# A change to a kernel

A Trainium2 kernel in Tile. Each change is traced through the code before it is run; then its result is given, and at the end why.

## The inputs

From the reference program:

~~~python
D_MODEL = 1024
BATCH = 1
SEQ = 256
DEPTH = 2
DEC_BATCH = 1
DEC_SEQ = 32
PAST_LEN = 512
CHUNK = 64
N_MIXERS = 2
N_A_LAYERS = (DEPTH + 1) // 2
N_B_LAYERS = DEPTH // 2
LRU_WIDTH = D_MODEL
LRU_HEADS = 8
LRU_BLOCK = LRU_WIDTH // LRU_HEADS
LRU_CONV_WIDTH = 4
LRU_C = 8.0
CF_CONV_WIDTH = 31
PEER_HEADS = 8
PEER_NKEYS = 128
PEER_NEXPERTS = PEER_NKEYS * PEER_NKEYS
PEER_DK = 256
PEER_TOPK = 16
PEER_BLOCK = 256
EPS = 1e-6
kernel_name = "hybrid_rglru_conformer_peer_stream"
_first_inputs = setup_inputs
_narrow_inputs = setup_inputs
~~~

The reference program's inputs, by name, type and shape:

~~~text
x_prompt: float32 [1, 256, 1024]
x_sample: float32 [1, 32, 1024]
c_prompt: float32 [1, 1024]
c_sample: float32 [1, 1024]
state_lru_h: float32 [1, 1, 1024]
state_lru_conv: float32 [1, 1, 3, 1024]
state_dwconv: float32 [1, 1, 30, 1024]
ada_w: float32 [2, 1024, 6144]
ada_b: float32 [2, 6144]
norm_mix: float32 [2, 1024]
norm_ffn: float32 [2, 1024]
norm_final: float32 [1024]
lru_w_in: float32 [1, 1024, 2048]
lru_b_in: float32 [1, 2048]
lru_conv_w: float32 [1, 4, 1024]
lru_conv_b: float32 [1, 1024]
lru_gate_a_w: float32 [1, 8, 128, 128]
lru_gate_a_b: float32 [1, 1024]
lru_gate_x_w: float32 [1, 8, 128, 128]
lru_gate_x_b: float32 [1, 1024]
lru_lambda: float32 [1, 1024]
lru_w_out: float32 [1, 1024, 1024]
lru_b_out: float32 [1, 1024]
cf_w_pw1: float32 [1, 1024, 2048]
cf_b_pw1: float32 [1, 2048]
cf_dw_w: float32 [1, 31, 1024]
cf_dw_b: float32 [1, 1024]
cf_ln_g: float32 [1, 1024]
cf_ln_b: float32 [1, 1024]
cf_w_pw2: float32 [1, 1024, 1024]
cf_b_pw2: float32 [1, 1024]
peer_w_q: float32 [2, 1024, 2048]
peer_k1: float32 [2, 128, 128]
peer_k2: float32 [2, 128, 128]
peer_u: float32 [2, 16384, 1024]
peer_v: float32 [2, 16384, 1024]
~~~

## The kernel

This version passes the check below. Parts that the changes do not touch are left out, as marked.

~~~python
import math
from contextlib import ExitStack
import concourse.bass as bass
import concourse.tile as tile
from concourse import mybir
from concourse.masks import make_identity
from concourse._compat import with_exitstack
F32 = mybir.dt.float32
F32R = mybir.dt.float32r
I32 = mybir.dt.int32
U32 = mybir.dt.uint32
AF = mybir.ActivationFunctionType
# ... lines 13 to 16 left out
P = 128
# ... lines 18 to 22 left out
NE = 16384
# ... lines 24 to 26 left out
ET = NE // P
# ... lines 28 to 34 left out
BIG = ET * NP
NB = 2
@with_exitstack
def trunk_kernel(ctx: ExitStack, tc: tile.TileContext, I: dict, O: list):
# ... lines 39 to 41 left out
    const = ctx.enter_context(tc.tile_pool(name="const", bufs=1))
    bigp = ctx.enter_context(tc.tile_pool(name="bigp", bufs=1))
    strm = ctx.enter_context(tc.tile_pool(name="strm", bufs=2))
    work = ctx.enter_context(tc.tile_pool(name="work", bufs=2))
    psA = ctx.enter_context(tc.tile_pool(name="psA", bufs=4, space=PSUM))
    psB = ctx.enter_context(tc.tile_pool(name="psB", bufs=4, space=PSUM))
    drp = ctx.enter_context(tc.tile_pool(name="drp", bufs=1, space=DRAM))
# ... lines 49 to 70 left out
    G.iota(iota, [[1, P]], base=0, channel_multiplier=0, allow_small_or_imprecise_dtypes=True)
    offs = const.tile([P, TOPK], F32, name="offs")
    for i in range(TOPK):
        G.memset(offs[:, i:i + 1], float(OFF[i]))
    dmask = const.tile([P, 32], F32, name="dmask")
    V.tensor_tensor(dmask, ident[:, 0:32], ident[:, 32:64], op=ALU.add)
    V.tensor_tensor(dmask, dmask, ident[:, 64:96], op=ALU.add)
    V.tensor_tensor(dmask, dmask, ident[:, 96:128], op=ALU.add)
    vec_items = []
    vcol = {}
    def vec(name, ap, rows):
        vcol[name] = sum(r for _, _, r in vec_items)
        vec_items.append((name, ap, rows))
    def flat(name):
        ap = I[name]
        return ap.rearrange(" ".join("abcdef"[:len(ap.shape)]) + " -> (" + " ".join("abcdef"[:len(ap.shape)]) + ")")
    def fvec(name, lo=0, n=None, key=None):
        ap = flat(name)
        n = ap.shape[0] if n is None else n
        vec(key or name, ap[lo:lo + n].rearrange("(r p) -> r p", p=P), n // P)
    fvec("c_prompt")
    fvec("c_sample")
    fvec("norm_mix")
    fvec("ada_b")
    for n in ("lru_b_in", "lru_conv_w", "lru_conv_b", "lru_gate_a_b", "lru_gate_x_b", "lru_lambda", "lru_b_out",
              "state_lru_h", "state_lru_conv", "norm_ffn", "norm_final", "cf_b_pw1", "cf_dw_b", "cf_ln_g", "cf_ln_b",
              "cf_b_pw2"):
        fvec(n)
    nrows = sum(r for _, _, r in vec_items)
    nvt = -(-nrows // P)
    vecT = const.tile([P, nvt * P], F32, name="vecT")
    vec_rows = {}
    def load_vec(b, eng):
        rt = vec_rows[b] = scr[:, 2048 + b * P:2048 + (b + 1) * P]
        if nrows < (b + 1) * P:
            V.memset(rt, 0.0)
        r0 = 0
        for name, ap, rows in vec_items:
            lo, hi = max(r0, b * P), min(r0 + rows, (b + 1) * P)
            if lo < hi:
                eng.dma_start(rt[lo - b * P:hi - b * P], ap[lo - r0:hi - r0])
            r0 += rows
    def finish_vec(b):
        pt = bank()
        TE.transpose(pt[:, :P], vec_rows[b], ident)
        V.tensor_copy(vecT[:, b * P:(b + 1) * P], pt[:, :P])
    def vc(name, j=0, n=1):
        return vecT[:, vcol[name] + j:vcol[name] + j + n]
    GRP = ((0, 0, NP), (1, NP, T))
    def v8(off, w=T):
# ... lines 121 to 127 stand in the diff
            self.extra = []
            self.post_first = False
    class Thread:
        def __init__(self, ops, group=None):
            self.ops, self.pos, self.last, self.step, self.group = ops, 0, None, -1, group
    items = []
    threads = []
    budget = {"V": 0.0, "S": 0.0, "G": 0.0}
    CAP = {"V": 2.6, "S": 2.6, "G": 2.0}
    rate = {"next": 0}
    def run_threads(n):
        started = {}
        for th in list(threads):
            if th.group is not None:
                k = started.get(th.group[0], 0)
                if k >= th.group[1]:
                    continue
                started[th.group[0]] = k + 1
            while th.pos < len(th.ops):
                op = th.ops[th.pos]
                eng, cost, fn = op[:3]
                if eng == "R":
                    if n < rate["next"]:
                        break
                    rate["next"] = max(rate["next"], n) + cost
                    th.pos += 1
                    continue
                if eng == "C":
                    if not fn():
                        break
                    th.pos += 1
                    continue
                hop = op[3] if len(op) > 3 else (0 if eng == th.last or th.last is None else 1)
                if n < th.step + hop:
                    break
                if eng in budget:
                    if budget[eng] < min(cost, CAP[eng]):
                        break
                    budget[eng] -= cost
                else:
                    for e in budget:
                        budget[e] += cost
                fn()
                th.last, th.step = eng, n
                th.pos += 1
            if th.pos == len(th.ops):
                threads.remove(th)
                if th.group is not None:
                    started[th.group[0]] -= 1
    def drain_threads():
        while threads:
            for e in budget:
                budget[e] = 1e9
            run_threads(drain_threads.n)
            drain_threads.n += 8
        for e in budget:
            budget[e] = 0.0
        rate["next"] = 0
    drain_threads.n = 1 << 30
    def run_stream():
        N = len(items)
        rings, first = {}, {}
        for k, main in enumerate(items):
            for it in [main] + main.extra:
                rings.setdefault(it.ring, []).append(it)
                first.setdefault(it.ring, k)
        def load_next(ring):
            if rings[ring]:
                rings[ring].pop(0).load()
        def stage(k, what):
            if not 0 <= k < N:
                return
            it = items[k]
            f = getattr(it, what)
            if f is not None:
                f()
            last = "prep" if it.prep is not None else "split" if it.split is not None else "pe"
            if what == last:
                load_next(it.ring)
            for e in it.extra:
                f = getattr(e, what)
                if f is not None:
# ... lines 210 to 225 stand in the diff
            if not 0 <= n < N:
                continue
            stage(n, "pe")
            it = items[n]
            for e, u in zip("VSG", it.use):
                budget[e] = min(CAP[e], budget[e] + it.tpe + sum(x.tpe for x in it.extra) - u)
# ... lines 232 to 238 stand in the diff
    def mm3(ps, w, a, n):
        k = 0
        for wi, ais in ((0, (0, 1)), (1, (0,))):
            for c in range(C):
                for ai in ais:
# ... lines 244 to 256 stand in the diff
                    nc.sync.dma_start(r3[32 * q:32 * q + 32],
                                      col[q * 256:(q + 1) * 256].rearrange("(b d) f -> d b f", d=32))
            else:
                nc.sync.dma_start(r3, col.rearrange("(c p) f -> p c f", p=P))
        def split():
            st["w"] = split_w(st["raw"], pool)
# ... lines 263 to 270 stand in the diff
    ring_pos = {}
    def ada_unit(l, u, ring, pre=None, now=False):
        st = {}
        out = []
        for k in range(C):
            pos = ring_pos[ring[0]] = ring_pos.get(ring[0], -1) + 1
            def load(k=k, pos=pos):
                st[k] = bview(ring[1] + pos % ring[2] * 1024, 1024)
                nc.sync.dma_start(st[k], I["ada_w"][l, k * P:(k + 1) * P, u * D:(u + 1) * D])
            def pe(k=k):
                if k == 0:
                    st["ps"] = bank(True)
                for j in range(2):
                    g = k % 2 * 2 + j
                    TE.matmul(st["ps"][32 * g:32 * g + 32, :], scT[:, k, :], st[k][:, j * 512:(j + 1) * 512],
                              start=(k < 2), stop=(k >= C - 2))
            out.append(Item(load, pe, tpe=0.5, ring=(ring[0], ring[2]), pre=pre if k == 0 else None))
        def tr(m):
            def f():
                TE.transpose(st["ps"][:, m * P:(m + 1) * P], st["row", m % 2], ident)
            return f
        def cp(m):
            def f():
                row = st["row", m % 2] = work.tile([P, P], F32, tag="vrow", name="arow")
                S.copy(row, st["ps"][:, m * P:(m + 1) * P])
            return f
        def fin():
            src = st["ps"].rearrange("p (m r h w) -> p r h m w", m=4, r=2, h=2)
            b = vc("ada_b", l * 48 + u * 8, 8).rearrange("p (h m) -> p h m", h=2)
            for g in range(2):
                dst = adaT[l][:, g, u * 8:(u + 1) * 8].rearrange("p (h m) -> p h m", h=2)
                V.tensor_tensor(dst, src[:, 0, :, :, g], b, op=ALU.add)
                V.tensor_tensor(dst, src[:, 1, :, :, g], dst, op=ALU.add)
        def post():
            if now:
                for m in range(4):
                    cp(m)()
                    tr(m)()
                fin()
            else:
                threads.append(Thread([("S", 0.2, cp(0)), ("S", 0.2, cp(1)), ("P", 0.15, tr(0)), ("P", 0.15, tr(1)),
                                       ("S", 0.2, cp(2)), ("S", 0.2, cp(3)), ("P", 0.15, tr(2)), ("P", 0.15, tr(3)),
                                       ("V", 0.4, fin)]))
        out[-1].post = post
        return out
    def ada(l, g, which, c):
        return adaT[l][:, g, which * 8 + c:which * 8 + c + 1]
    def ada8(l, g, which):
        return adaT[l][:, g, which * 8:which * 8 + 8]
    def sq_mm(ps, src8, sq8, c):
# ... lines 321 to 330 left out
        ps = bank()
# ... lines 332 to 335 left out
    def mod_scale(l, gname, sc):
        for g, lo, hi in GRP:
            V.scalar_tensor_tensor(modA[:, g], ada8(l, g, sc), 1.0, vc(gname, l * C, C), op0=ALU.add, op1=ALU.mult)
    def sample_mod(l, x8, r, out8, sh, lo=NP):
        bc = [P, C, NS]
        o = out8[:, :, lo:lo + NS]
# ... lines 342 to 344 left out
    def split_hi(src8, c, lo=0, hi=T):
        S.copy(rnd8[0][:, c, lo:hi], src8[:, c, lo:hi])
    def split_lo(src8, c, lo=0, hi=T):
        V.tensor_tensor(rnd8[1][:, c, lo:hi], src8[:, c, lo:hi], rnd8[0][:, c, lo:hi].bitcast(F32), op=ALU.subtract)
# ... lines 349 to 361 left out
    def to_blocks(fn, dst8, src8, c, lo, hi):
        q, bh = c // 2, c % 2
        for b4 in range(4):
            i0 = slice(32 * b4, 32 * b4 + 32)
            fn(dst8[32 * q:32 * q + 32, 4 * bh + b4, lo:hi], src8[i0, c, lo:hi], b4, i0)
    shp = const.tile([P, 2, C], F32, name="shp")
    def residual(l, x8, tmp8, xm8, ps, c, which, bname, stat):
        for g, lo, hi in GRP:
            V.tensor_scalar(tmp8[:, c, lo:hi], ps[:, lo:hi], vc(bname, c), ada(l, g, which, c),
# ... lines 371 to 406 left out
    eidx = work.tile([P, NS], U32, name="eidx", bufs=1)
    gsel = work.tile([P, NS], F32, name="gsel", bufs=1)
    zs = work.tile([P, NS], F32, name="zs", bufs=1)
    smx = work.tile([P, 2 * HEADS + 2], F32, name="smx", bufs=1)
    gz = big.rearrange("p (i t) -> p i t", t=NP)
    HK = HEADS * TOPK
    def peer_items(l, st, x8, sq8, hT8, hp8, rep8, ada_list):
# ... lines 414 to 417 left out
        def keys():
            kr = [scr[:, 3072 + i * P:3072 + (i + 1) * P] for i in range(2)]
            pt = {}
            def load():
                for i, n in enumerate(("peer_k1", "peer_k2")):
                    nc.sync.dma_start(kr[i], I[n][l])
# ... lines 424 to 427 left out
            return Thread([("D", 0, load), ("P", 0.2, tr, 4),
                           ("V", 0.3, lambda: V.tensor_copy(kT.rearrange("p n k -> p (n k)"), pt[0][:, :2 * P]))])
        st["keys"] = keys
        def begin():
# ... lines 432 to 436 left out
            def lo(b):
# ... lines 438 to 443 left out
            staggered((0, scale), (1, hi), (2, lo))
# ... lines 445 to 486 left out
        def wq_post(h, half):
            def post(ps):
                k = 2 * h + half
                q = scr[:, 1152 + half * T:1152 + (half + 1) * T]
                sc = scr[:, 1728 + half * 256:1728 + half * 256 + 256].rearrange("p (a k) -> p a k", a=2)
                S.copy(q, ps[:, :T])
                def scores():
                    pt = st["sc", k] = bank()
                    for tt in range(2):
                        TE.matmul(pt[:, tt * P:(tt + 1) * P], q[:, tt * P:(tt + 1) * P], kT[:, half],
                                  start=True, stop=True)
                    if k == 0:
                        st["ss"] = bank(True)
                    j = h // 2
                    o = (half * 2 + h % 2) * P
                    TE.matmul(st["ss"][32 * j:32 * j + 32, o:o + P], q[:, NP:T], kT[:, half], start=True, stop=True)
                def ev():
                    S.copy(sc.rearrange("p a k -> p (a k)"), st.pop(("sc", k))[:, :2 * P])
                def top():
                    top16(*[(vals[half][:, tt * HEADS + h], idxs[half][:, tt * HEADS + h], sc[:, tt])
                            for tt in range(2)])
                ops = [("P", 0.7, scores), ("S", 0.35, ev), ("V", 1.4, top)]
                if k == 15:
                    ops += [("S", 0.5, lambda: S.copy(ssc.rearrange("p i h k -> p (i h k)"), st.pop("ss")))]
                    for i in range(2):
                        ops.append(("V", 1.4, lambda i=i: top16(
                            *[(vals[i][:, 2 * HEADS + hl], idxs[i][:, 2 * HEADS + hl], ssc[:, i, hl])
                              for hl in range(2)])))
                    ops.append(("V", 0, start_select))
                threads.append(Thread(ops))
            return post
        def select_ops():
# ... lines 519 to 608 left out
            def ev(tt):
                def f():
                    pt = st.pop(("slot", tt))
# ... lines 612 to 624 left out
        def gate_ops(g):
# ... lines 626 to 650 left out
            def ev():
# ... lines 652 to 656 left out
                if nz < ET:
# ... lines 658 to 671 left out
        def z_item(i):
            s = {}
            def load():
                s["raw"] = raw_tile()
                r3 = s["raw"].rearrange("p (e d) -> p e d", e=4)
                rows = U[l, i * P:(i + 1) * P]
                for q in range(4):
                    nc.sync.dma_start(r3[32 * q:32 * q + 32],
                                      rows[:, q * 256:(q + 1) * 256].rearrange("(eb ee) d -> ee eb d", eb=4))
            def prep():
                s["ut"] = strm.tile([P, 1024], F32, tag="ut", name="ut", bufs=2)
                V.transpose(s["ut"].rearrange("p (b e n) -> p e b n", b=8, e=4),
                            s["raw"].rearrange("p (e b n) -> p e b n", e=4, b=8))
            def split():
                pool_lo = lo_on_pool(i)
                it.use = (1.5, 1.3, 2.4) if pool_lo else (2.6, 1.3, 0)
                s["w"] = split_w(s["ut"], pool_lo)
# ... lines 689 to 692 left out
            def post():
                ps = st["zb"].rearrange("p (i t) -> p i t", i=2)
                nt = st["nt"]
                dst = gz[:, i - 1:i + 1, :]
                if nt < NP:
                    S.activation(dst[:, :, nt:], ps[:, :, nt:], AF.Gelu_apprx_tanh)
                if nt:
                    S.activation(ps[:, :, :nt], ps[:, :, :nt], AF.Gelu_apprx_tanh)
                    V.tensor_tensor(dst[:, :, :nt], ps[:, :, :nt], dst[:, :, :nt], op=ALU.mult)
                st["nz"] = i + 1
            it = Item(load, pe, prep=prep, split=split, post=post if i % 2 else None, tpe=2.9)
            return it
        hs_v = scr[:, 2 * D:3 * D]
        lz = scr[:, 2 * D:3 * D].rearrange("p (s t) -> p s t", s=NS)
        fin = {}
        def s_up(s):
            gt = scr[:, (s % 2) * D:(s % 2 + 1) * D]
            def ga():
                if s == 0:
                    nc.sync.dma_start(hs_v, hsave)
                G.indirect_dma_start(out=gt, out_offset=None, in_=Uf,
                                     in_offset=bass.IndirectOffsetOnAxis(ap=eidx[:, s:s + 1], axis=0))
            def dot():
                V.scalar_tensor_tensor(gt, gt, 1.0, hs_v, op0=ALU.mult, op1=ALU.mult, accum_out=zs[:, s:s + 1])
            ops = [("R", 1.6, None), ("G", 0.1, ga), ("V", 1.3, dot, 2)]
            if s == NS - 1:
                def act():
                    S.activation(zs, zs, AF.Gelu_apprx_tanh)
                def mid():
                    V.tensor_tensor(zs, zs, gsel, op=ALU.mult)
                    V.tensor_tensor(lz, dmask.unsqueeze(1).to_broadcast([P, NS, NS]),
                                    zs.unsqueeze(2).to_broadcast([P, NS, NS]), op=ALU.mult)
                    for j in range(NS):
                        threads.append(Thread(s_down(j), group=("down%d" % l, 2)))
                ops += [("S", 0.2, act, 2), ("V", 1.4, mid, 2)]
            return ops
        def s_down(s):
            gt = scr[:, (s % 2) * D:(s % 2 + 1) * D]
            def ga():
                G.indirect_dma_start(out=gt, out_offset=None, in_=Vf,
                                     in_offset=bass.IndirectOffsetOnAxis(ap=eidx[:, s:s + 1], axis=0))
            def mm():
                if s == 0:
                    st["sps"] = bank()
                for half in range(2):
                    g = 2 * (s % 2) + half
                    TE.matmul(st["sps"][32 * g:32 * g + 32, :], lz[:, s], gt[:, half * 512:(half + 1) * 512],
                              start=(s < 2), stop=(s >= NS - 2))
            ops = [("R", 1.6, None), ("G", 0.1, ga), ("P", 0.9, mm, 3)]
            if s == NS - 1:
                ops += fin["sample"]
            return ops
        acc = [[None, None], [None, None]]
        wsp = {}
# ... lines 747 to 753 stand in the diff
                    assert st["nt"] == NP
                if i % 2 == 0 and i:
                    split_gz()
                s["w"] = split_w(s["raw"])
            def split_gz():
                o = (i // 2 % 4) * 2 * NP
                w = wsp[i // 2] = [r[:, o:o + 2 * NP] for r in rnd]
                src = gz[:, i:i + 2, :].rearrange("p i t -> p (i t)")
                S.copy(w[0], src)
                V.tensor_tensor(w[1], src, w[0].bitcast(F32), op=ALU.subtract)
            def pe():
                if i == 0:
                    for tt in range(2):
                        for half in range(2):
                            acc[tt][half] = bank(True)
                w = wsp[i // 2]
                order = [(b, aa, tt) for b, aa in ((0, (0, 1)), (1, (0,))) for tt in range(2)]
                if i == ET - 1:
                    order.sort(key=lambda o: o[2])
                for b, aa, tt in order:
                    if True:
                        c0 = (i % 2) * NP + tt * P
                        for a in aa:
# ... lines 777 to 783 stand in the diff
            z = z_item(i)
            if i == 0:
                z.pre = begin
            out.append(z)
            if 1 <= i <= HEADS:
                for half in range(2):
                    out.append(dense_item(I["peer_w_q"][l], 2 * i - 2 + half, wq_post(i - 1, half), perm=True,
                                          pool=True))
            elif i:
# ... lines 793 to 800 stand in the diff
        sq, r = scr[:, 0:C * NS].rearrange("p (c t) -> p c t", c=C), scr[:, C * NS:(C + 1) * NS]
        def ev():
            S.copy(tm, st["sps"])
        def tr():
            s["pt"] = bank()
            for c in range(4):
                TE.transpose(s["pt"][:, c * P:(c + 1) * P], tm[:, c * P:(c + 1) * P], ident)
        def up():
            red = scr[:, 3328:3328 + 256].rearrange("p (c h t) -> p c h t", c=4, h=2)
            src = s["pt"].rearrange("p (c b h t) -> p c b h t", c=4, b=2, h=2)
            V.tensor_copy(red, src[:, :, 0])
            V.tensor_tensor(red, red, src[:, :, 1], op=ALU.add)
            for k in range(C):
                V.scalar_tensor_tensor(x8[:, k, NP:T], red[:, k % 4, k // 4], ada(l, 1, 5, k), x8[:, k, NP:T],
                                       op0=ALU.mult, op1=ALU.add)
        def mm():
            s["ps"] = bank()
            for c in range(C):
                TE.matmul(s["ps"][:, :NS], ones, sq[:, c, :], start=(c == 0), stop=(c == C - 1))
        return [("S", 0.5, ev), ("P", 0.6, tr), ("V", 1.5, up),
                ("S", 0.4, lambda: S.activation(sq, x8[:, :, NP:T], AF.Square)), ("P", 0.6, mm),
                ("S", 0.3, lambda: S.activation(r, s["ps"][:, :NS], AF.Sqrt, bias=eps)),
                ("V", 0.3, lambda: V.reciprocal(r, r)), ("X", 0, lambda: done(r), 0)]
    tst = const.tile([P, 8], F32, name="tst")
    def rows_of(col8, dst, o=512):
        s = {}
        def diag(h):
            def f():
                s["d"] = scr[:, o:o + 512]
                for c in range(4):
                    V.tensor_scalar(s["d"][:, c * P:(c + 1) * P], ident, col8[:, 4 * h + c:4 * h + c + 1], None,
                                    op0=ALU.mult)
            return f
        def mm(h):
            def f():
                s["ps"] = bank()
                TE.matmul(s["ps"], ones, s["d"], start=True, stop=True)
            return f
        def ev(h):
            return lambda: S.activation(dst[:, h * 512:(h + 1) * 512], s["ps"], AF.Copy, scale=float(D))
        return [op for h in range(2) for op in (("V", 0.9, diag(h)), ("P", 0.9, mm(h)), ("S", 0.5, ev(h)))]
    def token_rows(x8, xt):
        s = {}
        def tr(tt, h):
            def f():
                s["ps"] = bank()
                for c in range(4):
                    TE.transpose(s["ps"][:, c * P:(c + 1) * P], x8[:, 4 * h + c, tt * P:(tt + 1) * P], ident)
            return f
        def ev(tt, h):
# ... lines 851 to 866 left out
    def with_ada(its, units):
        for k, it in enumerate(its):
            n = 2 if 3 <= k < 10 else 1
            it.extra = units[:n]
            del units[:n]
        for it in its[2 * C:]:
            it.post_first = True
# ... lines 874 to 945 left out
    def rec_post(c):
        def post(ps):
            S.activation(XP[:, c, PO:PO + NP], ps[:, :NP], AF.Identity, bias=vc("lru_b_in", C + c))
            S.activation(XP[:, c, SO:SO + NS], ps[:, NP:T], AF.Identity, bias=vc("lru_b_in", C + c))
            def conv():
                for lo, hi, o0 in ((0, NP, PO), (NP, T, SO)):
                    n = hi - lo
                    V.tensor_scalar(XC[:, c, lo:hi], XP[:, c, o0 - 3:o0 - 3 + n], vc("lru_conv_w", c),
                                    vc("lru_conv_b", c), op0=ALU.mult, op1=ALU.add)
                    for k in range(1, 4):
                        V.scalar_tensor_tensor(XC[:, c, lo:hi], XP[:, c, o0 - 3 + k:o0 - 3 + k + n],
                                               vc("lru_conv_w", k * C + c), XC[:, c, lo:hi], op0=ALU.mult, op1=ALU.add)
            s = {}
            def gates():
                for n in range(2):
                    s[n] = bank()
                    TE.matmul(s[n][:, :T], GW[:, n, c], XC[:, c, :], start=True, stop=True)
            def sig():
                for n, dst, b in ((0, RA, "lru_gate_a_b"), (1, IB, "lru_gate_x_b")):
                    S.activation(dst[:, c, :], s[n][:, :T], AF.Sigmoid, bias=vc(b, c))
                S.activation(ML[:, c, :], RA[:, c, :], AF.Tanh, scale=sp[:, 4, c:c + 1])
            def ib():
                G.tensor_tensor(IB[:, c, :], IB[:, c, :], XC[:, c, :], op=ALU.mult)
                if c == C - 1:
                    lru_tail()
            threads.append(Thread([("V", 1.8, conv), ("P", 1.0, gates), ("S", 1.2, sig), ("G", 0.9, ib)]))
        return post
# ... lines 973 to 987 left out
                                 ALU.mult, ALU.add)
        vops = [("V", 0.75, lambda c=c: v1(c), 0) for c in range(C)]
        sops = [("S", 0.33, lambda c=c: ex(c), 0) for c in range(C)]
        for c in range(C):
            sops += [("C", 0, lambda c=c: n["v1"] >= min(C, c // 4 * 4 + 4)), ("S", 0.33, lambda c=c: sq(c), 0)]
            vops += [("C", 0, lambda c=c: n["sq"] > c), ("V", 0.95, lambda c=c: v2(c), 0)]
        threads.append(Thread(sops))
        threads.append(Thread(vops))
    def gate_post(c):
        def post(ps):
            S.activation(GATE[:, c, :], ps[:, :T], AF.Identity, bias=vc("lru_b_in", c))
        return post
    def pre_wout():
        drain_threads()
        mod_scale(0, "norm_ffn", 4)
        threads.append(stp0["keys"]())
        staggered((0, lambda c: S.activation(GATE[:, c, :], GATE[:, c, :], AF.Gelu_apprx_tanh)),
                  (0, lambda c: V.tensor_tensor(hT8[:, c, :], ML[:, c, :], GATE[:, c, :], op=ALU.mult)),
                  (1, lambda c: split_hi(hT8, c)), (2, lambda c: split_lo(hT8, c)))
    def state0():
        so = scr[:, 3400:3464]
        V.tensor_copy(so[:, 0:8], ML[:, :, NP - 1])
        V.tensor_copy(so[:, 8:16], ML[:, :, T - 1])
        V.tensor_copy(so[:, 16:40].rearrange("p (k c) -> p c k", k=3), XP[:, :, PO + NP - 3:PO + NP])
        V.tensor_copy(so[:, 40:64].rearrange("p (k c) -> p c k", k=3), XP[:, :, SO + NS - 3:SO + NS])
        rows_out(so, 64, [(0, 8, rp(h_p)), (8, 16, rp(h_s)), (16, 40, rp(cv_p)), (40, 64, rp(cv_s))])
    y_p, y_s, h_p, cv_p, dw_p, h_s, cv_s, dw_s = O
    def rp(ap):
        d = " ".join("abcd"[:len(ap.shape)])
        return ap.rearrange(d + " -> (" + d + ")").rearrange("(r p) -> r p", p=P)
    load_vec(0, nc.scalar)
    finish_vec(0)
    x_in()
    def pre_ada0():
        start0()
    stp0, stp1 = {}, {}
    ra, rb, rc = ("ada0", 11056, 6), ("ada1", 0, 4), ("ada2", 60 * NP, 6)
    a00 = ada_unit(0, 0, ra, pre=pre_ada0, now=True) + ada_unit(0, 1, ra, now=True)
    a00[6].pre = x_T
    a00[12].pre = lru_consts
    items += a00
    a01 = [it for u in (2, 4, 3) for it in ada_unit(0, u, rb)]
    d = []
    for c in range(C):
        d.append(dense_item(w_in, C + c, rec_post(c),
                            pre=(lambda: norm0(hT8)) if c == 0 else None))
    for c in range(C):
        d.append(dense_item(w_in, c, gate_post(c)))
    for c in range(C):
        d.append(dense_item(w_out, c, (lambda c: lambda ps: residual(0, x8, sq8, hp8, ps, c, 2, "lru_b_out", stp0))(c),
# ... lines 1038 to 1043 stand in the diff
    pre_b = it0[0].pre
    def pre_peer0():
        drain_threads()
        pre_b()
    it0[0].pre = pre_peer0
    BY_V, BY_SHIFT = (0, 1, 2, 7), (3, 4, 5, 6)
    o = 0
    DWW = bview(o, 4 * 1024).rearrange("p (c q j m) -> p c q j m", c=4, q=4, j=8); o += 4096
    SW = 30 + NP + 30 + NS
    GLU = v8(o, SW); o += C * SW
    x8b = v8(o); o += C * T
    tms = bview(o, 512); o += 512
    TMB = bview(o, 2 * D).rearrange("p (a d) -> p a d", a=2)
    RTS = bview(o, 5 * P)
    SH = bview(o, 16 * SW).rearrange("p (c q t) -> p c q t", c=4, q=4); o += 16 * SW
    XTO = o
    XTB = bview(o, 2 * D).rearrange("p (a d) -> p a d", a=2); o += 2 * D
    G2R = bview(o, D); o += D
    hs8 = v8(o, NS); o += C * NS
    rd = ("ada3", o, 4); o += 4096
    assert o <= HP
    D8 = v8(XT0)
    DPO, DSO = 30, 30 + NP + 30
    OW = SW - 30
    wv = scr[:, 3072:3072 + 2 * P].rearrange("p (b r) -> p b r", b=2)
    TAPS = scr[:, 3584:3584 + 4 * CW]
    CA = [scr[:, 640 + i * 320:640 + i * 320 + OW] for i in range(2)]
    CG, CT = scr[:, 3072:3072 + OW], [bview(XTO + i * 320, OW) for i in range(9)]
    CM, CD, CV = (scr[:, 1536 + (i + 1) * T:1536 + (i + 2) * T] for i in range(3))
    dw = I["cf_dw_w"][0]
    def tap(c, k):
        i = k * 3 + c if c < 3 else 3 * CW + k
        return TAPS[:, i:i + 1]
    def conv_loads():
        V.memset(RTS[:, :2 * P], 0.0)
        for b in range(2):
            for sh in range(4):
                n = 8 if sh < 3 else 7
                nc.sync.dma_start(RTS[:16 * n, b * P + 32 * sh:b * P + 32 * sh + 32],
                                  dw[sh::4, b * 512:(b + 1) * 512].rearrange("j (r m) -> j r m", m=32))
        nc.sync.dma_start(RTS[:3 * CW, 2 * P:3 * P], dw[:, :3 * P].rearrange("k (c p) -> k c p", p=P))
        nc.sync.dma_start(RTS[3 * CW:4 * CW, 2 * P:3 * P], dw[:, 7 * P:])
        for b in range(2):
            nc.sync.dma_start(RTS[:120, (3 + b) * P:(4 + b) * P],
                              I["state_dwconv"][0, 0, 15 * b:15 * b + 15].rearrange("k (c p) -> (k c) p", p=P))
    def conv_consts():
        ops = []
        s = {}
        def tr():
# ... lines 1093 to 1114 left out
    vs = len(it0) - ET
# ... lines 1116 to 1121 left out
    def at_v(its, i, fn):
        it = its[len(its) - ET + i]
        it.pre = chain(it.pre, fn)
# ... lines 1125 to 1169 left out
    def gt_post(c):
        def post(ps):
            S.activation(scr[:, (c % 2) * T:(c % 2 + 1) * T], ps[:, :T], AF.Sigmoid, bias=vc("cf_b_pw1", C + c))
        return post
    def val_post(c):
        def post(ps):
            sg = scr[:, (c % 2) * T:(c % 2 + 1) * T]
            V.scalar_tensor_tensor(GLU[:, c, DPO:DPO + NP], ps[:, :NP], vc("cf_b_pw1", c), sg[:, :NP],
                                   op0=ALU.add, op1=ALU.mult)
            V.scalar_tensor_tensor(GLU[:, c, DSO:DSO + NS], ps[:, NP:T], vc("cf_b_pw1", c), sg[:, NP:T],
                                   op0=ALU.add, op1=ALU.mult)
            if c in BY_V:
                conv_vector(c)
            elif c % 2 == 0:
                conv_shift(c - 1)
        return post
    def conv_vector(c):
        last = c == C - 1
        own = 21 if last else CW
        def some(k0, k1):
            def f():
# ... lines 1191 to 1198 left out
                if k1 == own:
# ... lines 1200 to 1202 left out
                    for lo, hi, o0 in ((0, NP, 0), (NP, T, DSO - 30)):
                        V.tensor_tensor(D8[:, c, lo:hi], CA[0][:, o0:o0 + hi - lo], CA[1][:, o0:o0 + hi - lo],
# ... lines 1205 to 1219 left out
        threads.append(Thread(ops, group=("conv", 1)))
# ... lines 1221 to 1250 left out
            def mean():
                if n == 1:
                    st1["m4"] = bank(True)
                TE.matmul(st1["m4"][:, :T], ones, D8[:, c, :], start=(n == 1), stop=(n == 4))
            ops = [("P", 0.3, mean)]
            if n == 4:
                ops.append(("S", 0.4, lambda: S.activation(CM, st1["m4"][:, :T], AF.Copy, scale=2.0)))
                ops.append(("X", 0, lambda: [moments(k) for k in done[:4]], 0))
                st1["m"] = True
            threads.append(Thread(ops))
        else:
            moments(c)
    def moments(c):
        def sub():
            V.tensor_tensor(D8[:, c, :], D8[:, c, :], CM, op=ALU.subtract)
        def sq():
            S.activation(sq8[:, c, :], D8[:, c, :], AF.Square)
        def mm():
            n = st1["n"] = st1.get("n", 0) + 1
            if n == 1:
                st1["s1"], st1["s2"] = bank(True), bank(True)
            TE.matmul(st1["s1"][:, :T], ones, D8[:, c, :], start=(n == 1), stop=(n == C))
            TE.matmul(st1["s2"][:, :T], ones, sq8[:, c, :], start=(n == 1), stop=(n == C))
        threads.append(Thread([("V", 0.4, sub), ("S", 0.4, sq), ("P", 0.5, mm)]))
    def pre_pw2():
        drain_threads()
        assert st1["n"] == C
        mod_scale(1, "norm_ffn", 4)
        threads.append(Thread([("P", 0, state1, 3)]))
        threads.append(stp1["keys"]())
        r = scr[:, 1536:1536 + T]
        S.copy(CD, st1["s1"][:, :T])
        S.activation(CV, st1["s1"][:, :T], AF.Square)
        V.tensor_tensor(CV, st1["s2"][:, :T], CV, op=ALU.subtract)
        S.activation(r, CV, AF.Sqrt, bias=eps)
        for c in range(C):
            (V, G)[c % 2].tensor_tensor(D8[:, c, :], D8[:, c, :], CD, op=ALU.subtract)
        V.reciprocal(r, r)
        staggered((0, lambda c: V.tensor_tensor(D8[:, c, :], D8[:, c, :], r, op=ALU.mult)),
                  (1, lambda c: S.activation(hT8[:, c, :], D8[:, c, :], AF.Silu, bias=vc("cf_ln_b", c),
                                             scale=vc("cf_ln_g", c))),
                  (2, lambda c: split_hi(hT8, c)), (3, lambda c: split_lo(hT8, c)))
    a2 = [it for u in (2, 4, 3) for it in ada_unit(1, u, rd)]
    d = []
    for n, c in enumerate((0, 1, 3, 4, 2, 5, 6, 7)):
        d.append(dense_item(I["cf_w_pw1"][0], C + c, gt_post(c), pre=pre_pw1 if n == 0 else None, pool=True))
        d.append(dense_item(I["cf_w_pw1"][0], c, val_post(c), pool=True))
    for c in range(C):
        d.append(dense_item(I["cf_w_pw2"][0], c,
# ... lines 1300 to 1305 stand in the diff
            for b in range(2):
                so = scr[:, 3400:3520]
                V.tensor_copy(so.rearrange("p (k c) -> p c k", c=C), GLU[:, :, o0 + 15 * b:o0 + 15 * b + 15])
                rows_out(so, 120, [(0, 120, dst[0, 0, 15 * b:15 * b + 15].rearrange("k (c p) -> (k c) p", p=P))])
    it1, acc1, fin1 = peer_items(1, stp1, x8b, sq8, hT8, hp8, rep8, ada_unit(1, 5, ("ada4", 60 * NP, 6)))
    pre_c = it1[0].pre
    def pre_peer1():
        drain_threads()
        pre_c()
    it1[0].pre = pre_peer1
    o = 0
    x8c = v8(o); o += C * T
    XTC = bview(o, 2 * D).rearrange("p (a d) -> p a d", a=2); o += 2 * D
    TMC = bview(o, 2 * D).rearrange("p (a d) -> p a d", a=2); o += 2 * D
    G2C = bview(o, D); o += D
    NFR = bview(o, D); o += D
    tmc = bview(o, 512); o += 512
    ys8 = v8(o, NS); o += C * NS
    yo = bview(o, D); o += D
    def side1(r):
        def norm():
            bc = [P, C, NS]
            V.tensor_tensor(ys8, x8c[:, :, NP:T], r.unsqueeze(1).to_broadcast(bc), op=ALU.mult)
            V.tensor_tensor(ys8, ys8, vc("norm_final", 0, C).unsqueeze(2).to_broadcast(bc), op=ALU.mult)
        s = {}
        ops = [("V", 0.9, norm)]
        for h in range(2):
            def tr(h=h):
                s["ps"] = bank()
                for c in range(4):
                    TE.transpose(s["ps"][:NS, c * P:(c + 1) * P], ys8[:, 4 * h + c, :], ident)
            def ev(h=h):
                S.copy(yo[:NS, h * 512:(h + 1) * 512], s["ps"][:NS])
                if h:
                    nc.sync.dma_start(y_s[0], yo[:NS])
            ops += [("P", 0.5, tr), ("S", 0.5, ev)]
        threads.append(Thread(rows_of(ada8(1, 0, 5), G2C) + token_rows(x8c, XTC)))
        threads.append(Thread(ops + rows_of(vc("norm_final", 0, C), NFR, 1024)))
    fin1["sample"] = sample_out(1, stp1, x8c, tmc, side1)
    at_v(it1, 64, lambda: x_back(x8c))
    items += it1
    run_stream()
    drain_threads()
    rs = prompt_out(acc1, XTC, TMC, G2C)
    for tt, hs in HALF:
        V.scalar_tensor_tensor(TMC[:, tt, hs], XTC[:, tt, hs], rs[:, tt:tt + 1], NFR[:, hs], op0=ALU.mult, op1=ALU.mult)
        nc.sync.dma_start(y_p[0, tt * P:(tt + 1) * P, hs], TMC[:, tt, hs])
_INS = ['x_prompt', 'x_sample', 'c_prompt', 'c_sample', 'state_lru_h', 'state_lru_conv', 'state_dwconv', 'ada_w', 'ada_b',
        'norm_mix', 'norm_ffn', 'norm_final', 'lru_w_in', 'lru_b_in', 'lru_conv_w', 'lru_conv_b', 'lru_gate_a_w',
        'lru_gate_a_b', 'lru_gate_x_w', 'lru_gate_x_b', 'lru_lambda', 'lru_w_out', 'lru_b_out', 'cf_w_pw1', 'cf_b_pw1',
# ... lines 1356 to 1378 left out
~~~

## The check

Each version is built for the chip and then run in the instruction-level simulator with its race detector on. The run must end, and the outputs must be finite and agree with the reference within bounds. A version can fail by a data race, a semaphore race, a deadlock, NaN or inf, wrong values, a read of memory that it has not written, or a refusal by the build. The simulator fills memory that was never written with NaN and refuses most reads of bytes that still belong to an earlier tile. Tile gives a tile its slot at its first write; tiles of one tag take their slots in the order in which the code first writes them, while other ready work may be reordered; a deadlock over slots is found when the kernel is built.

## Change 1, to the kernel above

~~~diff
--- before.py
+++ after.py
@@ -121,7 +121,7 @@
         return bview(off, C * w).rearrange("p (c t) -> p c t", c=C)
     class Item:
         def __init__(self, load, pe, prep=None, split=None, post=None, pre=None, tpe=2.9, use=(0, 0, 0),
-                     ring=("raw", 3)):
+                     ring=("raw", 2)):
             self.load, self.pe, self.prep, self.split, self.post, self.pre = load, pe, prep, split, post, pre
             self.tpe, self.use = tpe, use
             self.ring = ring
@@ -210,16 +210,16 @@
                     f()
                 if what == "pe":
                     load_next(e.ring)
-        for n in range(-4, N + 1):
+        for n in range(-5, N + 1):
             for r, k in first.items():
-                if n == max(k - 6, -4):
+                if n == max(k - 6, -5):
                     for _ in range(r[1]):
                         load_next(r)
             early = 0 <= n - 1 < N and items[n - 1].post_first
             if early:
                 stage(n - 1, "post")
-            stage(n + 2, "prep")
-            stage(n + 1, "split")
+            stage(n + 3, "prep")
+            stage(n + 2, "split")
             if not early:
                 stage(n - 1, "post")
             stage(n, "pre")
@@ -232,7 +232,7 @@
             run_threads(n)
     def split_w(src, pool_lo=False):
         hi = strm.tile([P, 1024], F32R, tag="hi", name="hi", bufs=3)
-        lo = strm.tile([P, 1024], F32R, tag="lo", name="lo", bufs=2)
+        lo = strm.tile([P, 1024], F32R, tag="lo", name="lo", bufs=3)
         S.copy(hi, src)
         (G if pool_lo else V).tensor_tensor(lo, src, hi.bitcast(F32), op=ALU.subtract)
         return hi, lo
@@ -244,13 +244,16 @@
                     TE.matmul(ps, w[wi][:, c * P:(c + 1) * P], a[ai][:, c, :n], start=(k == 0), stop=(k == 3 * C - 1))
                     k += 1
     rnd8 = [r.rearrange("p (c t) -> p c t", c=C) for r in rnd]
-    def raw_tile():
-        return strm.tile([P, 1024], F32, tag="raw", name="raw", bufs=3)
+    def raw_tile(it=None):
+        return strm.tile([P, 1024], F32, tag=it.ring[0] if it else "raw", name="raw", bufs=2)
+    def alternate(its):
+        for it in its[1::2]:
+            it.ring = ("ut", 2)
     def dense_item(w_ap, fc, post, pre=None, perm=False, pool=False):
         st = {}
         col = w_ap[:, fc * P:(fc + 1) * P]
         def load():
-            st["raw"] = raw_tile()
+            st["raw"] = raw_tile(st["it"])
             r3 = st["raw"].rearrange("p (c f) -> p c f", c=C)
             if perm:
                 for q in range(4):
@@ -263,8 +266,9 @@
         def pe():
             st["ps"] = bank()
             mm3(st["ps"][:, :T], st["w"], rnd8, T)
-        return Item(load, pe, split=split, post=lambda: post(st["ps"]), pre=pre, tpe=3.2,
-                    use=(0, 1.3, 2.4) if pool else (1.2, 1.3, 0))
+        it = st["it"] = Item(load, pe, split=split, post=lambda: post(st["ps"]), pre=pre, tpe=3.2,
+                             use=(0, 1.3, 2.4) if pool else (1.2, 1.3, 0))
+        return it
     scT = const.tile([P, C, 32], F32, name="scT")
     V.memset(scT, 0.0)
     adaT = [const.tile([P, 2, 48], F32, name=f"adaT{l}") for l in range(2)]
@@ -747,7 +751,7 @@
         def v_item(i):
             s = {}
             def load():
-                s["raw"] = raw_tile()
+                s["raw"] = raw_tile(s["it"])
                 nc.sync.dma_start(s["raw"], VV[l, i * P:(i + 1) * P])
             def split():
                 if i == 0:
@@ -777,7 +781,8 @@
                             for half in range(2):
                                 TE.matmul(acc[tt][half], w[a][:, c0:c0 + P], s["w"][b][:, half * 512:(half + 1) * 512],
                                           start=(i == 0 and a == 0 and b == 0), stop=(i == ET - 1 and b == 1))
-            return Item(load, pe, split=split, pre=split_gz if i == 0 else None, tpe=2.72, use=(1.5, 1.3, 0))
+            it = s["it"] = Item(load, pe, split=split, pre=split_gz if i == 0 else None, tpe=2.72, use=(1.5, 1.3, 0))
+            return it
         out = []
         ada_list = list(ada_list)
         for i in range(ET):
@@ -793,8 +798,9 @@
                 z.extra = ada_list[:1 + i % 2]
                 del ada_list[:1 + i % 2]
         assert not ada_list
-        for i in range(ET):
-            out.append(v_item(i))
+        vs = [v_item(i) for i in range(ET)]
+        alternate(vs[8:])
+        out += vs
         return out, acc, fin
     def sample_out(l, st, x8, tm, done):
         s = {}
@@ -1038,6 +1044,7 @@
                             pre=pre_wout if c == 0 else None))
     d[2 * C + 1].pre = state0
     with_ada(d, a01)
+    alternate(d[:16])
     items += d
     a1 = ada_unit(0, 5, rc) + [it for u in range(2) for it in ada_unit(1, u, rc)]
     it0, acc0, fin0 = peer_items(0, stp0, x8, sq8, hT8, hp8, rep8, a1)
@@ -1300,6 +1307,7 @@
                             (lambda c: lambda ps: residual(1, x8b, sq8, hp8, ps, c, 2, "cf_b_pw2", stp1))(c),
                             pre=pre_pw2 if c == 0 else None))
     with_ada(d, a2)
+    alternate(d[:16])
     items += d
     def state1():
         for o0, dst in ((DPO + NP - 30, dw_p), (DSO + NS - 30, dw_s)):
~~~

### Trace

1. The hunks in order.
- `Item` default ring goes from ("raw", 3) to ("raw", 2).
- `run_stream` starts at -5, and prep and split each move one step earlier (n+3 and n+2).
- In `split_w`, tag "lo" goes from 2 to 3 bufs.
- `raw_tile(it)` takes its tag from `it.ring[0]`, with `bufs=2`. `alternate` moves every second item to ring ("ut", 2).
- `dense_item` and `v_item` keep a handle to their own item for `load`.
- `alternate(vs[8:])` is applied in `peer_items`, and `alternate(d[:16])` in both layers.
- Tag "ut" is now shared by the `z_item` transposed tile and by the DMA targets of alternated items.

2. Space. "raw", "ut", "hi" and "lo" tiles are 1024 fp32, 4096 bytes per partition. "raw" loses one buffer and "lo" gains one. "ut" stays at `bufs=2` with the same [P, 1024] F32 shape. The sum does not change, so no space fault comes from here.

3. The handle. Does `st["it"]` exist when `load` runs? `load` is called only from `load_next` inside `run_stream`, long after `it = st["it"] = Item(...)` has run. `alternate` sets `it.ring` after construction and before `run_stream`, which collects `rings.setdefault(it.ring, [])` at its start, so ring and tag agree. `z_item` calls `raw_tile()` with no argument and gets "raw", matching its default ring.

4. Depth of hi and lo. At step n, split(n+2) comes before pe(n), so the live tiles are those of n, n+1 and n+2: three. "hi" has 3 and "lo" now has 3. That matches exactly. For "ut" within z items alone, prep(n+3) is traced before split(n+2), so tiles n+3 and n+2 are live: two of two.

5. The start. For ring ("raw", 2) or ("ut", 2), priming happens at `n == max(k - 6, -5)`. The first split user k is split at n = k-2, four steps later. The ada rings have no split and are used at pe. Priming comes before every first use.

6. Order of "raw" releases where z and dense items mix. Take z1, dA, dB, z2 at positions k to k+3. prep(z1) runs at n = k-3, split(dA) at k-1, then at n = k prep(z2) and after it split(dB). With z1 and dA primed, prep(z1) calls for dB, and split(dA) calls for z2. At n = k prep(z2) calls for the next item while dB is still unread. That load may have to wait for dB's tile, but split(dB) needs only dB's own bytes, which were loaded earlier. Nothing closes a cycle on "raw".

7. `split_gz` one step earlier. For i = 2 it runs at the step of v0, and it writes `o = (i // 2 % 4) * 2 * NP`, the second of four parts. For i = 8 it returns to part 0 at the step of v6, after the matmuls of v0 and v1. Its source `gz[:, 2:4]` was written by early z posts. The last z post, at v0's step, touches `gz[:, 126:128]` only. The assertion `st["nt"] == NP` is now met one step earlier; the lines that set `nt` are left out, so whether it still holds there cannot be read off.

8. The "ut" ring over the whole item list. Is it emptied before z items use the tag? `rings` is built once from all `items`, and `run_stream()` is called once, after `items += it1`. The members in order are d[1], d[3], ..., d[15] of layer 0 (eight items), then vs[9], vs[11], ... of the first peer, then layer 1's d[1], and so on.

The ring is primed with d[1] and d[3]. Each member's split runs `load_next(it.ring)`:
- split(d[1]) loads d[5]
- split(d[3]) loads d[7]
- a middle trip, split(d[7]), loads d[11]
- split(d[11]) loads d[15]
- split(d[13]) loads vs[9]
- split(d[15]) loads vs[11]

`load_next` has no bound on distance: `if rings[ring]: rings[ring].pop(0).load()`.

9. What this does to the slots. The tile of vs[9] is first written by its DMA `nc.sync.dma_start(s["raw"], VV[l, ...])` as d[13]'s tile is released, and that of vs[11] as d[15]'s is released. Both of the two "ut" slots now belong to vs[9] and vs[11]. Their only readers are `S.copy(hi, src)` and the subtraction in `split_w`, traced at the split of those items, after the eight remaining d items, all 128 z items and the first v items.

10. The z items come in between. prep of z0 makes `s["ut"] = strm.tile([P, 1024], F32, tag="ut", name="ut", bufs=2)` and writes it with `V.transpose`. This is the next first write of the tag after vs[11]'s, and both slots are held, so it must have a release of vs[9] or vs[11].

11. Can the scheduler release vs[9] by taking its split early? That split writes a "hi" tile. Tiles of one tag are first written in code order, so vs[9]'s hi comes after z0's hi. z0's hi is written by `S.copy(hi, src)` with src = z0's "ut" tile, which cannot exist before the slot is free. The chain is therefore: z0 ut waits for vs[9] or vs[11] released, which waits for that item's hi, which waits for z0's hi, which waits for z0 ut. The same holds for vs[11]. Reordering other ready work does not break it.

12. Could the loads of vs[9] and vs[11] be delayed past z0's write? Their first writes precede z0's in the code for tag "ut", so the order is fixed. The DMA source is the input VV, and each slot it needs comes free after the splits of d[13] and d[15], so nothing delays them. Before the change no load was made into "ut", and the raw ring followed item order.

13. Layer 1 repeats the pattern: after its d[13] and d[15], the second peer's vs[9] and vs[11] would take the slots ahead of its z items. It is not reached.

14. Weighing. The circular wait over the two "ut" slots is certain on every schedule and should be met when the kernel is built, before any value is simulated. The unseen `nt` assertion is only a possible earlier refusal. The forecast is a deadlock over slots at z0's transpose.

Verdict before the run: it deadlocks (chance of passing: 3 in 100).

### Result

The version deadlocked.

~~~text
DeadlockException: Deadlock detected!
Tile raw_1488 (needed by I-1489, InstDMACopy from kernel.py::683) is waiting for a slot of tag 'raw' (without tag= or offset=, a tile's tag is its name) of pool 'strm' (bufs=2); all of that tag's slots are held by raw_1390, raw_1438.
Tile ut_1486 (needed by I-1487, InstStreamTranspose from kernel.py::687) is waiting for a slot of tag 'ut' (without tag= or offset=, a tile's tag is its name) of pool 'strm' (bufs=2); all of that tag's slots are held by raw_1063, raw_974.
If the tiles on a line above must be live at the same time, raise bufs= for their tag or give some of them another tag.
  line 1383, in kernel: with _tile.TileContext(nc) as tc:
~~~

## Trying a fix

Steps 8 to 11 found it: ut_1486 (I-1487) is z0's transpose tile; raw_1063 and raw_974 are the early loads of vs[9] and vs[11]. The 'raw' line, raw_1488 against raw_1390 and raw_1438, is the next z load behind it. "ut" rings must not prefetch across z items.

~~~diff
--- before.py
+++ after.py
@@ -247,7 +247,7 @@
     def raw_tile(it=None):
         return strm.tile([P, 1024], F32, tag=it.ring[0] if it else "raw", name="raw", bufs=2)
-    def alternate(its):
+    def alternate(its, run):
         for it in its[1::2]:
-            it.ring = ("ut", 2)
+            it.ring = ("ut", 2, run)
     def dense_item(w_ap, fc, post, pre=None, perm=False, pool=False):
         st = {}
@@ -800,5 +800,5 @@
         assert not ada_list
         vs = [v_item(i) for i in range(ET)]
-        alternate(vs[8:])
+        alternate(vs[8:], l + 1)
         out += vs
         return out, acc, fin
@@ -1045,5 +1045,5 @@
     d[2 * C + 1].pre = state0
     with_ada(d, a01)
-    alternate(d[:16])
+    alternate(d[:16], 0)
     items += d
     a1 = ada_unit(0, 5, rc) + [it for u in range(2) for it in ada_unit(1, u, rc)]
@@ -1308,5 +1308,5 @@
                             pre=pre_pw2 if c == 0 else None))
     with_ada(d, a2)
-    alternate(d[:16])
+    alternate(d[:16], 1)
     items += d
     def state1():
~~~

Each run between z items gets its own ring while the tag stays "ut". The ring of vs[9] is primed at the step of vs[3], after the last z split; layer 1's d items continue it. At most two "ut" tiles are live in code order, and no buffer is added. The build got past every trace-time assertion, since the deadlock appears on leaving the context. The remaining risk is a fault in left-out lines that the deadlock hid, such as work tied to the earlier split. Chance of passing: 85 in 100.

The patched version passed the check.

The pass confirms that keeping "ut" rings from prefetching across z items cures the fault; the patched version was not run on a chip. It gives up only loads across those gaps: every alternated item keeps its "ut" tile, and run 2 covers the second peer. That layer 0's v items and layer 1's d items adjoin, sharing run 1, rests on left-out lines. In "raw_1063 and raw_974", the lower number is likely vs[9], loaded first.

## Why change 1 failed

The deciding rule is that tiles of one tag are first written in code order and a slot is reused only after its last reader. It bites here because `load_next` pops the next member of a ring without regard to distance, across tiles of the same tag that belong to no ring. Before the change no ring loaded into "ut"; only the z items' transposes wrote it, each read by the split of its own item, one step later.

On a chip. The build stops while the instructions are being ordered, so no program exists and nothing reaches a chip.

The trace in hindsight. The cause was reached before the run. Steps 8 to 11 decided it, and they hold: the `load_next` chain, both "ut" slots taken, then the "hi" order that forbids an early split.

Step 7 left `assert st["nt"] == NP` open because the lines that set `nt` are left out. The first result settles it: the build got as far as ordering instructions, so the assertion held. Step 13's layer 1 repeat never ran in the failing version; in the patched version the second peer's v items have a ring of their own, run 2, and the pass covers it.

To carry over. When a prefetch ring is made to share a tag with tiles written elsewhere, list the ring's members across the whole item list and check what its last loads before a gap hold, and whether the other tiles of that tag must be written before those are read.
